# Bilinear form out[b,k] = sum over i,j of x·weight·y

A Trainium2 kernel in Tile, and a series of changes to it. Each change is traced through the code, then its result is given.

The kernel views `weight` as 32 groups of [128, 2048], where partition 4·ip + kk holds one (ip, kk) row, and keeps all groups in `w_sb` as bf16. Group 0 comes as f32 into `w0` over the sync and scalar queues and is cast by two `nc.scalar.copy` instructions; the other groups are loaded by `nc.gpsimd` DMAs that cast. The vector engine builds the block-masked stationary operand `xblk` and copies into `y4` the rows of `y` that a PE matmul has replicated, and the PE accumulates eight `ic` products per pair of groups, or per single group, into one of eight PSUM banks. The vector engine then multiplies each group by `y4` and sums along j into a column of `acc`, which the sync queue stores to `out`. All of this stands in one `tc.tile_critical()` block, so the order rests on queue order and on hand-counted semaphores such as `s_w0`, `s_act`, `s_pe` and `s_dve`.

## The reference

~~~python
import numpy as np
def setup_inputs():
    batch, dim_i, dim_j, dim_k = 32, 256, 256, 128
    return {
        "x": np.random.randn(batch, dim_i).astype(np.float32),
        "y": np.random.randn(batch, dim_j).astype(np.float32),
        "weight": np.random.randn(dim_k, dim_i, dim_j).astype(np.float32),
    }
def reference(x: np.ndarray, y: np.ndarray, weight: np.ndarray) -> np.ndarray:
    return np.einsum('bi,bj,kij->bk', x, y, weight).astype(np.float32)
import numpy as _np_drawn
_drawn = setup_inputs
def setup_inputs():
    _np_drawn.random.seed(89404950)
    return _drawn()
~~~

## The kernel

This version passes the check below.

~~~python
from contextlib import ExitStack
import concourse.bass as bass
import concourse.tile as tile
from concourse import bass_utils, mybir
from concourse._compat import with_exitstack
UNITS = (8, 8, 6, 4, 3, 2, 1)
LAST = ((0, 4), (4, 6), (6, 7), (7, 8))
BANKS = 8
@with_exitstack
def kernel_body(
    ctx: ExitStack,
    tc: tile.TileContext,
    x: bass.AP,
    y: bass.AP,
    weight: bass.AP,
    out: bass.AP,
):
    nc = tc.nc
    P = 128
    f32 = mybir.dt.float32
    bf16 = mybir.dt.bfloat16
    mult = mybir.AluOpType.mult
    add = mybir.AluOpType.add
    B, I = x.shape
    _, J = y.shape
    K, _, _ = weight.shape
    KK = P // B
    IP = P // KK
    IC = I // IP
    G = K // KK
    Q = P // 32
    assert KK * B == P and IP * KK == P and IC * IP == I and G * KK == K
    assert sum(UNITS) == G and B == 32
    sb = ctx.enter_context(tc.tile_pool(name="sb", bufs=1))
    pp = ctx.enter_context(tc.tile_pool(name="pp", bufs=1, space=bass.MemoryType.PSUM))
    w_v = weight.rearrange("(kk g) (ip ic) j -> g ip kk (ic j)", kk=KK, ic=IC)
    w_sb = sb.tile([P, G, IC * J], bf16, name="w_sb")
    w0 = sb.tile([P, IC * J], f32, name="w0")
    x_sb = sb.tile([B, I], f32, name="x_sb")
    y_sb = sb.tile([B, J], f32, name="y_sb")
    ident = sb.tile([P, P], f32, name="ident")
    mask = sb.tile([P, KK], f32, name="mask")
    spread = sb.tile([B, B, KK], f32, name="spread")
    x_rep = sb.tile([B, IC, IP, KK], f32, name="x_rep")
    xt = sb.tile([P, IC, B], f32, name="xt")
    xblk = sb.tile([P, IC, B, KK], bf16, name="xblk")
    y4 = sb.tile([P, J], f32, name="y4")
    tmp = sb.tile([P, G, J], bf16, name="tmp")
    acc = sb.tile([P, G], f32, name="acc")
    ps = pp.tile([P, BANKS, 2, J], f32, name="ps")
    units, g = [], 0
    for n in UNITS:
        units.append([(h, min(2, g + n - h)) for h in range(g, g + n, 2)])
        g += n
    prods = [p for u in units for p in u]
    sem_of = {}
    for g0, n in prods[:-1]:
        s = tc.alloc_semaphore(f"w{g0}")
        for g in range(g0, g0 + n):
            sem_of[g] = s
    s_last = [tc.alloc_semaphore(f"wl{lo}") for lo, _ in LAST]
    s_w0 = tc.alloc_semaphore("w0f")
    s_x = tc.alloc_semaphore("x")
    s_y = tc.alloc_semaphore("y")
    s_out = tc.alloc_semaphore("out")
    s_pool = tc.alloc_semaphore("pool")
    s_act = tc.alloc_semaphore("act")
    s_pe = tc.alloc_semaphore("pe")
    s_dve = tc.alloc_semaphore("dve")
    with tc.tile_critical():
        def quarter(eng, q):
            p0, p1 = q * P // 4, (q + 1) * P // 4
            eng.dma_start(
                out=w0[p0:p1, :], in_=w_v[0][p0 // KK:p1 // KK],
            ).then_inc(s_w0, 16)
        quarter(nc.sync, 0)
        quarter(nc.scalar, 1)
        quarter(nc.sync, 2)
        quarter(nc.scalar, 3)
        nc.scalar.dma_start(out=x_sb, in_=x).then_inc(s_x, 16)
        nc.sync.dma_start(out=y_sb, in_=y).then_inc(s_y, 16)
        def load(g):
            if g < G - 1:
                nc.gpsimd.dma_start(out=w_sb[:, g, :], in_=w_v[g]).then_inc(sem_of[g], 16)
                return
            for s, (lo, hi) in zip(s_last, LAST):
                nc.gpsimd.dma_start(
                    out=w_sb[:, g, lo * J:hi * J], in_=w_v[g][:, :, lo * J:hi * J],
                ).then_inc(s, 16)
        load(1)
        load(2)
        nc.gpsimd.memset(ident, 0.0).then_inc(s_pool, 1)
        nc.gpsimd.affine_select(
            out=ident, in_=ident, compare_op=mybir.AluOpType.not_equal, fill=1.0,
            base=0, pattern=[[-1, P]], channel_multiplier=1,
        )._wait_ge(s_pool, 1).then_inc(s_pool, 1)
        for g in range(3, G):
            load(g)
        for h in range(2):
            lo, hi = h * IC * J // 2, (h + 1) * IC * J // 2
            c = nc.scalar.copy(out=w_sb[:, 0, lo:hi], in_=w0[:, lo:hi])
            if h == 0:
                c._wait_ge(s_w0, 64)
            c.then_inc(s_act, 1)
        v = nc.vector
        n_dve = 0
        def done(ins):
            nonlocal n_dve
            n_dve += 1
            ins.then_inc(s_dve, 1)
            return n_dve
        x_cols = x_sb.rearrange("b (ip ic) -> b ic ip", ic=IC)
        for ic in range(IC):
            c = v.tensor_copy(
                out=x_rep[:, ic, :, :],
                in_=x_cols[:, ic, :].unsqueeze(2).to_broadcast([B, IP, KK]),
            )
            if ic == 0:
                c._wait_ge(s_x, 16)
            t_rep = done(c)
        v.wait_ge(s_dve, t_rep)
        for q in range(Q):
            c = v.transpose(
                out=xt[q * 32:(q + 1) * 32, :, :],
                in_=x_rep[:, :, q * IP // Q:(q + 1) * IP // Q, :],
            )
            done(c)
        c = v.tensor_copy(
            out=spread, in_=ident[:B, :B].unsqueeze(2).to_broadcast([B, B, KK]),
        )
        c._wait_ge(s_pool, 2)
        t_spread = done(c)
        c = v.tensor_reduce(
            out=mask, in_=ident.rearrange("p (ip kk) -> p kk ip", kk=KK),
            axis=mybir.AxisListType.X, op=add,
        )
        v.wait_ge(s_dve, done(c))
        for kk in range(KK):
            c = v.tensor_scalar(
                out=xblk[:, :, :, kk], in0=xt, scalar1=mask[:, kk:kk + 1],
                scalar2=None, op0=mult,
            )
            t_x = done(c)
        pe = nc.tensor
        n_pe = 0
        pe.wait_ge(s_y, 16)
        pe.matmul(
            out=ps[:, BANKS - 1, 0, :], lhsT=spread.rearrange("p b kk -> p (b kk)"),
            rhs=y_sb, start=True, stop=True,
        )._wait_ge(s_dve, t_spread).then_inc(s_pe, 1)
        n_pe += 1
        t_y = done(v.tensor_copy(out=y4, in_=ps[:, BANKS - 1, 0, :])._wait_ge(s_pe, n_pe))
        v.wait_ge(s_dve, t_y)
        def product(out, lhsT, rhs, ic, first, last, load):
            return pe.add_instruction(mybir.InstMatmult(
                name=nc.get_next_instruction_name(), engine=mybir.EngineType.PE,
                ins=[pe.lower_ap(rhs), pe.lower_ap(lhsT)], outs=[pe.lower_ap(out)],
                start_tensor_calc=first, stop_tensor_calc=last,
                tile_size=(P, P), tile_position=(0, 0), ldweights=load,
            ))
        freed = {b: 0 for b in range(BANKS)}
        freed[BANKS - 1] = t_y
        bank, held = 0, None
        seen = {s_dve.name: 0}
        pe.wait_ge(s_dve, t_x)
        at_dve = t_x
        for u, unit in enumerate(units):
            banks = [(bank + i) % BANKS for i in range(len(unit))]
            bank += len(unit)
            up = (len(units) - 1 - u) % 2 == 0
            order = range(IC) if up else range(IC - 1, -1, -1)
            for n_ic, ic in enumerate(order):
                for b, (g, n) in zip(banks, unit):
                    if n_ic == 0 and freed[b] > at_dve:
                        pe.wait_ge(s_dve, freed[b])
                        at_dve = freed[b]
                    if n_ic == 0 and g == 0:
                        pe.wait_ge(s_act, 2)
                    c = product(
                        ps[:, b, :n, :], xblk[:, ic, :, :].rearrange("p b kk -> p (b kk)"),
                        w_sb[:, g:g + n, ic * J:(ic + 1) * J], ic,
                        first=(n_ic == 0), last=(n_ic == IC - 1), load=(held != ic),
                    )
                    held = ic
                    if g + n == G:
                        for s, (lo, _) in zip(s_last, LAST):
                            if lo == ic:
                                c._wait_ge(s, 16)
                    elif n_ic == 0:
                        c._wait_ge(sem_of[g], 16 * (n - (g == 0)))
                    if n_ic == IC - 1:
                        c.then_inc(s_pe, 1)
            for b, (g, n) in zip(banks, unit):
                n_pe += 1
                for h in range(n):
                    c = v.tensor_tensor_reduce(
                        out=tmp[:, g + h, :], in0=ps[:, b, h, :], in1=y4, scale=1.0, scalar=0.0,
                        op0=mult, op1=add, accum_out=acc[:, g + h:g + h + 1],
                    )
                    if h == 0:
                        c._wait_ge(s_pe, n_pe)
                    freed[b] = done(c)
        out_v = out.rearrange("b (kk g) -> b kk g", kk=KK)
        nc.sync.dma_start(out=out_v, in_=acc)._wait_ge(s_dve, n_dve).then_inc(s_out, 16)
        nc.sync.wait_ge(s_out, 16)
_INS = ['x', 'y', 'weight']
_OUTS = [((32, 128), 'float32')]
def kernel(**inputs):
    import numpy as _np
    import concourse.bacc as _bacc
    import concourse.tile as _tile
    from concourse import mybir as _mybir
    from concourse.bass_utils import run_bass_kernel_spmd as _run
    nc = _bacc.Bacc("TRN2", target_bir_lowering=False, num_devices=1)
    arrays, args = {}, []
    for name in _INS:
        a = _np.ascontiguousarray(inputs[name])
        if a.dtype.kind in "iu":
            a = a.astype(_np.int64)
        arrays[f"in_{name}_dram"] = a
        args.append(nc.dram_tensor(f"in_{name}_dram", a.shape, _mybir.dt.from_np(a.dtype), kind="ExternalInput").ap())
    for i, (shape, dtype) in enumerate(_OUTS):
        dt = _mybir.dt.from_np(_np.dtype(dtype))
        args.append(nc.dram_tensor(f"out_{i}_dram", shape, dt, kind="ExternalOutput").ap())
    with _tile.TileContext(nc) as tc:
        kernel_body(tc, *args)
    r = _run(nc, [arrays], core_ids=[0])
    got = tuple(r.results[0][f"out_{i}_dram"] for i in range(len(_OUTS)))
    return got[0]
~~~

## The check

Each version is built for the chip and then run in the instruction-level simulator with its race detector on. The run must end, and the outputs must be finite and agree with the reference within bounds. A version can fail by a data race (a PSUM bank conflict among them), a semaphore race, a deadlock, NaN or inf, wrong values, a read of memory that it has not written, or a refusal by the build. The simulator fills memory that was never written with NaN and refuses most reads of bytes that still belong to an earlier tile. Tile gives a tile its slot at its first write; tiles of one tag take their slots in the order in which the code first writes them, while other ready work may be reordered; a deadlock over slots is found when the kernel is built.

## Change 1, to the kernel above

~~~diff
--- before.py
+++ after.py
@@ -100,7 +100,7 @@
             lo, hi = h * IC * J // 2, (h + 1) * IC * J // 2
             c = nc.scalar.copy(out=w_sb[:, 0, lo:hi], in_=w0[:, lo:hi])
             if h == 0:
-                c._wait_ge(s_w0, 64)
+                c._wait_ge(s_w0, 32)
             c.then_inc(s_act, 1)
         v = nc.vector
         n_dve = 0
~~~

The first `nc.scalar.copy` out of `w0` now waits for `s_w0` to reach 32 instead of 64, while the four `quarter` loads stay as they are. Two things are to be checked: whether `s_w0` at 32 means that every partition of `w0` the copies read has landed, and whether the PE's wait for `s_act` at 2 still implies a complete `w_sb[:, 0, :]`.

Four calls of `quarter` write `w0`: `nc.sync` loads partitions 0-31 and 64-95, `nc.scalar` loads 32-63 and 96-127. Each carries `.then_inc(s_w0, 16)`, so the full count is 64. `c._wait_ge(s_w0, 32)` is the only line that orders the copies behind these loads, and the first copy reads `w0[:, lo:hi]`, all 128 partitions of columns 0 to 1023.

With 32 of 64 increments in, at most two loads have posted their full 16. The Trainium skill's page "DMA: Bandwidth & Descriptors" states that only a load's full 16 shows its data has landed. That `nc.scalar` issued two quarters ahead of the copy is an order of issue, not of completion. The copy can be released with at least two quarters outstanding, and it then reads rows of `w0` that nothing has written.

Each copy adds 1 to `s_act`, so `pe.wait_ge(s_act, 2)` still passes only after both copies. It counts copies and not their contents, so it no longer implies a complete `w_sb[:, 0, :]`. The fault is met earlier, at the read of `w0`.

Verdict: it reads memory that it has not written, or goes out of bounds.

Result: the version read memory that it had not written, or went out of bounds.

~~~text
RuntimeError: Attempt to read data for sbuf tensor w0_62 (id: 7) accessed memory that's partially uninitialized
~~~

## Change 2, to the kernel above

~~~diff
--- before.py
+++ after.py
@@ -45,7 +45,7 @@
     xt = sb.tile([P, IC, B], f32, name="xt")
     xblk = sb.tile([P, IC, B, KK], bf16, name="xblk")
     y4 = sb.tile([P, J], f32, name="y4")
-    tmp = sb.tile([P, G, J], bf16, name="tmp")
+    tmp = sb.tile([P, J], f32, name="tmp")
     acc = sb.tile([P, G], f32, name="acc")
     ps = pp.tile([P, BANKS, 2, J], f32, name="ps")
     units, g = [], 0
@@ -68,15 +68,11 @@
     s_pe = tc.alloc_semaphore("pe")
     s_dve = tc.alloc_semaphore("dve")
     with tc.tile_critical():
-        def quarter(eng, q):
-            p0, p1 = q * P // 4, (q + 1) * P // 4
+        for h, eng in enumerate((nc.sync, nc.scalar)):
             eng.dma_start(
-                out=w0[p0:p1, :], in_=w_v[0][p0 // KK:p1 // KK],
+                out=w0[h * P // 2:(h + 1) * P // 2, :],
+                in_=w_v[0][h * IP // 2:(h + 1) * IP // 2],
             ).then_inc(s_w0, 16)
-        quarter(nc.sync, 0)
-        quarter(nc.scalar, 1)
-        quarter(nc.sync, 2)
-        quarter(nc.scalar, 3)
         nc.scalar.dma_start(out=x_sb, in_=x).then_inc(s_x, 16)
         nc.sync.dma_start(out=y_sb, in_=y).then_inc(s_y, 16)
         def load(g):
@@ -194,7 +190,7 @@
                 n_pe += 1
                 for h in range(n):
                     c = v.tensor_tensor_reduce(
-                        out=tmp[:, g + h, :], in0=ps[:, b, h, :], in1=y4, scale=1.0, scalar=0.0,
+                        out=tmp, in0=ps[:, b, h, :], in1=y4, scale=1.0, scalar=0.0,
                         op0=mult, op1=add, accum_out=acc[:, g + h:g + h + 1],
                     )
                     if h == 0:
@@ -202,6 +198,7 @@
                     freed[b] = done(c)
         out_v = out.rearrange("b (kk g) -> b kk g", kk=KK)
         nc.sync.dma_start(out=out_v, in_=acc)._wait_ge(s_dve, n_dve).then_inc(s_out, 16)
+    with tc.tile_critical():
         nc.sync.wait_ge(s_out, 16)
 _INS = ['x', 'y', 'weight']
 _OUTS = [((32, 128), 'float32')]
~~~

`tmp` becomes one f32 `[P, J]` tile shared by all reductions, `w0` is loaded in two halves instead of four quarters, and the `s_out` wait gets its own critical section. Two things are to be checked: whether every `tensor_tensor_reduce` may overwrite `tmp` without an added wait, and whether the `s_w0` increments add up to the count that the first `nc.scalar.copy` awaits.

Every `tensor_tensor_reduce` writes `tmp` from `nc.vector`, and no instruction reads it: the sums leave through `accum_out`, one column of `acc` per group. What an overwrite leaves in `tmp` therefore reaches no output. The first of these reductions waits for `s_pe` at 2, which leads to the second place.

`w0` now has two loads, each with `.then_inc(s_w0, 16)`, and no other line increments `s_w0`. Its final value is 2 · 16 = 32, while the first `nc.scalar.copy` still carries `c._wait_ge(s_w0, 64)`. That copy never starts, and the second stands behind it on the same queue, so `s_act` stays at 0.

The PE finishes the `y_sb` matmul, which brings `s_pe` to 1, and then stops at `pe.wait_ge(s_act, 2)` before its first product. `s_pe` stays at 1, so the first reduction never starts. `s_dve` stays at 19, the setup steps, while the store of `acc` needs `n_dve` = 19 + 32 = 51. `s_out` stays at 0 and `nc.sync.wait_ge(s_out, 16)` never passes: the kernel deadlocks.

Verdict: it deadlocks.

Result: the version deadlocked.

~~~text
DeadlockException: Deadlock detected!
simulate(): machine quiescent with 19 timeline(s) still parked — deadlock:
  core 0 I-119: parked on SemWait { wait: SyncWait { sync_type: semaphore, id: 120, ant_name: Some("w0f"), wait_mode: sem_ge_imm, wait_value: Some(64), wait_reg: None }, receive_overhead_ns: 8 }
  core 0 I-120: parked on DeviceAcquire { device: Engine { engine: Activation, component: WAIT_STAGE }, role: OTHER, parts: DeviceParts { mask: 65535, mode: 0 } }
  core 0 I-146: parked on SemWait { wait: SyncWait { sync_type: semaphore, id: 125, ant_name: Some("act"), wait_mode: sem_ge_imm, wait_value: Some(2), wait_reg: None }, receive_overhead_ns: 12 }
[cut]
~~~

## Change 3, to the kernel above

~~~diff
--- before.py
+++ after.py
@@ -68,15 +68,11 @@
     s_pe = tc.alloc_semaphore("pe")
     s_dve = tc.alloc_semaphore("dve")
     with tc.tile_critical():
-        def quarter(eng, q):
-            p0, p1 = q * P // 4, (q + 1) * P // 4
+        for h, eng in enumerate((nc.sync, nc.scalar)):
             eng.dma_start(
-                out=w0[p0:p1, :], in_=w_v[0][p0 // KK:p1 // KK],
+                out=w0[h * P // 2:(h + 1) * P // 2, :],
+                in_=w_v[0][h * IP // 2:(h + 1) * IP // 2],
             ).then_inc(s_w0, 16)
-        quarter(nc.sync, 0)
-        quarter(nc.scalar, 1)
-        quarter(nc.sync, 2)
-        quarter(nc.scalar, 3)
         nc.scalar.dma_start(out=x_sb, in_=x).then_inc(s_x, 16)
         nc.sync.dma_start(out=y_sb, in_=y).then_inc(s_y, 16)
         def load(g):
@@ -100,7 +96,7 @@
             lo, hi = h * IC * J // 2, (h + 1) * IC * J // 2
             c = nc.scalar.copy(out=w_sb[:, 0, lo:hi], in_=w0[:, lo:hi])
             if h == 0:
-                c._wait_ge(s_w0, 64)
+                c._wait_ge(s_w0, 32)
             c.then_inc(s_act, 1)
         v = nc.vector
         n_dve = 0
~~~

The four `quarter` loads of `w0` become two half loads, one on `nc.sync` and one on `nc.scalar`, and the first `nc.scalar.copy` waits for `s_w0` at 32. Two things are to be checked: whether each half of `w0` receives the matching rows of `w_v[0]`, and whether `s_w0` reaches 32 only when both halves have landed.

With `P` = 128 and `IP` = 32, the loop gives destination rows 0-63 with `w_v[0]` rows ip 0-15 on `nc.sync`, and rows 64-127 with ip 16-31 on `nc.scalar`. Each ip carries `KK` = 4 rows of `IC * J` = 2048 elements, so 16 values of ip fill 64 partitions. Partition 4·ip + kk starts the second half at 4 · 16 = 64. Both halves receive their matching rows, and together they cover all 128 partitions once.

Each half carries `.then_inc(s_w0, 16)` and nothing else increments `s_w0`, so 32 is the whole count. The two loads share the semaphore, but 32 cannot be reached while either lacks an increment. By the Trainium skill's page "DMA: Bandwidth & Descriptors", a load's full 16 means that all its data has landed.

The second copy has no wait of its own. It follows the first on the scalar queue, which the skill's page "PSUM — Partial Sum Buffer" calls strict FIFO. Both copies read complete rows, and `pe.wait_ge(s_act, 2)` still counts both.

Verdict: it passes the check.

Result: the version passed the check.
